# A change to a kernel

A Trainium2 kernel in raw Bass for eight cores. Each change is traced through the code before it is run; then its result is given, and at the end why.

## The inputs

From the reference program:

~~~python
D_MODEL = 1024
BATCH = 2
SEQ = 8192
DEPTH = 1
ATTN_HEADS = 8
HEAD_DIM = 64
ATTN_W = ATTN_HEADS * HEAD_DIM
MOBA_BLOCK = 256
MOBA_TOPK = 3
Q_CHUNK = 64
POOL_GROUPS = 4
POOL_GROUP_W = 128
POOL_W = POOL_GROUPS * POOL_GROUP_W
POOL_WINDOWS = (2, 4, 8, 16)
NUM_BUCKETS = 32
MAX_DISTANCE = 128
D_FF = 2816
CONV_W = 3
EPS = 1e-6
IN_W = 3 * ATTN_W + POOL_W + 2 * D_MODEL
def setup_inputs(seed: int = 0) -> dict:
    key = jax.random.key(seed)
    ks = jax.random.split(key, 20)
    L, D = DEPTH, D_MODEL
    nrm = lambda k, shape, s: jax.random.normal(k, shape, jnp.float32) * s
    return {
        "x": nrm(ks[0], (BATCH, SEQ, D), 1.0),
        "c": nrm(ks[1], (BATCH, D), 1.0),
        "ada_w": nrm(ks[2], (L, D, 6 * D), 0.1 * D ** -0.5),
        "ada_b": nrm(ks[3], (L, 6 * D), 0.02),
        "norm1_g": 1.0 + nrm(ks[4], (L, D), 0.05),
        "w_in": nrm(ks[5], (L, D, IN_W), D ** -0.5),
        "q_norm_g": 1.0 + nrm(ks[6], (L, HEAD_DIM), 0.05),
        "k_norm_g": 1.0 + nrm(ks[7], (L, HEAD_DIM), 0.05),
        "rel_bias": nrm(ks[8], (NUM_BUCKETS, ATTN_HEADS), 0.5),
        "pool_w": nrm(ks[9], (L, POOL_GROUPS, POOL_GROUP_W, POOL_GROUP_W), POOL_GROUP_W ** -0.5),
        "pool_scale": 1.0 + nrm(ks[10], (L, POOL_W), 0.1),
        "w_branch_attn": nrm(ks[11], (L, ATTN_W, D), ATTN_W ** -0.5),
        "w_branch_pool": nrm(ks[12], (L, POOL_W, D), POOL_W ** -0.5),
        "w_out": nrm(ks[13], (L, D, D), D ** -0.5),
        "norm2_g": 1.0 + nrm(ks[14], (L, D), 0.05),
        "w_up": nrm(ks[15], (L, D, 2 * D_FF), D ** -0.5),
        "conv_w": nrm(ks[16], (L, CONV_W, 2 * D_FF), CONV_W ** -0.5),
        "conv_b": nrm(ks[17], (L, 2 * D_FF), 0.02),
        "w_down": nrm(ks[18], (L, D_FF, D), D_FF ** -0.5),
    }
~~~

## The kernel

This version passes the check below. Parts that the changes do not touch are left out, as marked.

~~~python
import numpy as np
import ml_dtypes
from contextlib import ExitStack
import concourse.bass as bass
import concourse.mybir as mybir
from concourse.bass_utils import run_bass_kernel_spmd
F32 = mybir.dt.float32
BF16 = mybir.dt.bfloat16
AF = mybir.ActivationFunctionType
ALU = mybir.AluOpType
AX = mybir.AxisListType
NEG = -30000.0
# ... lines 13 to 17 left out
def build_nc():
# ... lines 19 to 56 left out
    SGS = nc.dram_tensor("SGS", [16, 128, QT], BF16, kind="Internal").ap()
# ... lines 58 to 61 left out
    with st:
        arena = st.enter_context(nc.sbuf_tensor("arena", [128, ARENA_KB * 256], F32))
        psum = st.enter_context(nc.psum_tensor("psum", [128, 4096], F32))
        a16 = arena.bitcast(BF16)
        ps16 = psum.bitcast(BF16)
        class Alloc:
# ... lines 68 to 70 left out
            def __call__(self, shape, dt, parts=128):
# ... lines 72 to 75 left out
                off = self.off
                self.off += (n * esz + 63) // 64 * 64
                assert self.off <= self.limit, (self.off, self.limit)
                base = arena if dt == F32 else a16
                v = base[0:parts, off // esz: off // esz + n]
# ... lines 81 to 85 left out
        def sem(name):
            return st.enter_context(nc.semaphore(name))
        def bank(i, n=512, parts=128, off=0):
            return psum[0:parts, i * 512 + off: i * 512 + off + n]
# ... lines 90 to 96 stand in the diff
        gk256 = G([1], F32)
        hflag = G([16], F32)
        onesb = G([2], BF16)
        negh = G([8], F32)
        kmeanT = G([8, 32], BF16)
        cT = G([8], F32)
        cact = G([8], F32)
        ada1c = G([16], F32)
        g1c = G([8], F32)
        mod1c = G([16], F32)
        G1c = G([8], F32)
        mod2c = G([32], F32)
        ada2c = G([32], F32)
        g2c = G([8], F32)
        G2c = G([8], F32)
        GM = Alloc(2.5, 26.5)
        gA = GM([17, 32], F32)
        gB = GM([17, 32], F32)
        gE = GM([17, 32], F32)
        Mf = GM([17, 96], BF16)
# ... lines 117 to 122 stand in the diff
        aacc0 = Alloc(26.5, 34.5)([2048], F32)
        T0 = Alloc(44.5, 129)
        Wqp = T0([8, 1024], BF16)
        Wkv = T0([8, 1024], BF16)
# ... lines 127 to 134 left out
        Kst = [T0([4, 512], BF16) for _ in range(2)]
        T1a = Alloc(129, 184)
        adaw = [T1a([2048], F32) for _ in range(6)]
# ... lines 138 to 146 left out
        sgst = T1c([16, 256], BF16)
# ... lines 148 to 151 left out
        TK = Alloc(205, 206)
        kms = TK([4, 32], F32)
        kmp = TK([4, 32], BF16)
# ... lines 155 to 224 left out
        win_v = win_d.rearrange("(k p) c -> p k c", p=128)
        adaw_v = adaw_d.rearrange("(k p) c -> k p c", p=128)
        KS_v = KS.rearrange("(hp two) d t -> (two d) hp t", two=2)
        QS_v = QS.rearrange("(hp two) d t -> (two d) hp t", two=2)
        VS_v = VS.rearrange("h p x -> p h x")
        SGS_v = SGS.rearrange("g p t -> p g t")
        wup_v = wup_d.rearrange("(k p) c -> p k c", p=128)
        wd_v = wdown_d.rearrange("(k p) c -> p k c", p=128)
        xoT_v = xoT_d.rearrange("(k p) t -> p k t", p=128)
        X1S_v = X1S.rearrange("(k p) t -> p k t", p=128)
# ... lines 235 to 241 stand in the diff
            if pos >= 1:
                wt = order[pos - 1]
                if wt < 56 and wt % 8 == 7:
                    waiting += [(wt // 8, gt) for gt in range(0, 16, 2)]
# ... lines 246 to 249 left out
        gate_tail = waiting + [(7, gt) for gt in range(0, 16, 2)]
        nsq_s, nsum_s, nrs0_s, nrs_s, kn_s = (sem(n) for n in ("norm_sq", "norm_sum", "norm_rs0", "norm_rs", "norm_done"))
        v_s, p_s, sg_s = (sem(n) for n in ("v_done", "p_done", "sg_done"))
        grp, last_grp = {}, {}
        freed = []
        norm_no, v_no, p_no, sg_no = {}, {}, {}, {}
# ... lines 256 to 269 left out
        for pos, wt in enumerate(order):
# ... lines 271 to 282 left out
        for pos in range(NPOS + 2):
            if pos >= 2 and order[pos - 2] < 64:
                ct_no["k", pos - 2] = len(ct_no)
            if 1 <= pos <= NPOS and (own(order[pos - 1]) or order[pos - 1] >= 64):
# ... lines 287 to 292 stand in the diff
        xt_in = [sem("xt_in%d" % i) for i in range(4)]
        const_s, idsel_s, ident_s, cact_s = (sem(n) for n in ("const", "idsel", "ident", "cact"))
        mod0_s, modmm_s, mod1_s, gq_s = (sem(n) for n in ("mod_acc", "mod_mm", "mod_cols", "gq"))
        xsq_s, xrs0_s, xrs_s, hb_s, tr_s, hT_s, hTh_s = (
            sem(n) for n in ("x_sq", "x_rs0", "x_rs", "x_scaled", "h_tr", "hT_done", "hTh_done"))
        mm_s, ctmm_s, ct_s = (sem(n) for n in ("proj_mm", "kq_tr", "kq_copied"))
        vst_out = [sem("vst_out%d" % i) for i in range(2)]
# ... lines 300 to 306 stand in the diff
                return hTs[pos % 2]
            return hTg[(wt // 8) % 2][:, :, (wt % 8 - 6) * 128:(wt % 8 - 5) * 128]
        has_q = lambda pos: own(order[pos]) or order[pos] >= 64
        tr_bank = lambda pos: 0 if pos % 2 == 0 else 7
        def sync_x(e, pos):
            wt = order[pos]
# ... lines 313 to 337 stand in the diff
                    wt = order[pos - 1]
# ... lines 339 to 341 left out
                if 2 <= pos <= NPOS + 1:
                    wt = order[pos - 2]
                    if wt < 64 and wt % 8 == 7:
                        sl = wt // 8
                        e.wait_ge(ct_s, ct_no["q", pos - 2] + 1)
                        e.dma_start(out=QS_v[:, :, sl * 256:(sl + 1) * 256], in_=Qst[sl % 2]).then_inc(qst_out[sl % 2], 16)
                    if wt == 65:
                        e.wait_ge(ct_s, ct_no["q", pos - 2] + 1)
                        e.dma_start(out=QS_v[:, :, 2048:2064], in_=Qsth).then_inc(qsth_out, 16)
                if pos >= 3:
                    wt = order[pos - 3]
                    if wt < 64 and wt % 4 == 3:
                        e.wait_ge(ct_s, ct_no["k", pos - 3] + 1)
                        e.dma_start(out=KS_v[:, :, (wt - 3) * 128:(wt + 1) * 128], in_=Kst[(wt // 4) % 2]).then_inc(kst_out[(wt // 4) % 2], 16)
                if 1 <= pos <= NPOS:
                    for sl, gt in gate_step[pos - 1]:
# ... lines 358 to 374 stand in the diff
            e.wait_ge(hb_s, pos + 1)
            if pos >= 2:
                e.wait_ge(hT_s, pos - 1)
            for k in range(8):
                tr = e.transpose(bank16(tr_bank(pos))[:, k * 128:(k + 1) * 128], hb[pos % 3][:, k * 128:(k + 1) * 128], ident_bf)
            tr.then_inc(tr_s, 1)
# ... lines 381 to 383 left out
        def tensor_gates(e, sl, gt):
            gi = grp["g", (sl, gt)]
            zb = RING[gi % 4]
            tensor_free(e, gi)
            if sl == 8:
# ... lines 389 to 392 left out
            else:
                for u in range(2):
                    for k in range(8):
                        mm = e.matmul(bank(zb, 256, off=u * 256), lhsT=Wg[:, k, (gt + u) * 128:(gt + u + 1) * 128], rhs=hTg[sl % 2][:, k, :],
                                      start=k == 0, stop=k == 7)
            mm.then_inc(mm_s, 1)
        def tensor_proj(e, kind, pos, W, col):
            gi = grp[kind, pos]
            zb = RING[gi % 4]
# ... lines 402 to 406 left out
        def tensor_tr_kq(e, kind, pos):
            n = ct_no[kind, pos]
            src = knp[pos % 3] if kind == "k" else qnp[pos % 2]
            e.wait_ge(kn_s, norm_no[kind, pos] + 1)
# ... lines 411 to 427 stand in the diff
                if pos < NPOS:
                    wt = order[pos]
                    e.wait_ge(hT_s, pos + 1)
                    if wt < 64:
                        if pos == 0:
                            e.wait_ge(Wkv_in[0], 16)
                        tensor_proj(e, "k", pos, Wkv, 0)
                        if pos == 0:
                            e.wait_ge(Wkv_in[1], 16)
                        tensor_proj(e, "v", pos, Wkv, 512)
# ... lines 438 to 445 left out
                if pos < NPOS:
                    for sl, gt in gate_step[pos]:
                        if sl == 0 and gt % 4 == 0:
                            e.wait_ge(Wg_in[gt // 4], 16)
# ... lines 450 to 455 left out
        def scalar_mod(e):
            e.wait_ge(cT_in, 16)
            e.activation(out=cact, in_=cT, func=AF.Silu).then_inc(cact_s, 1)
# ... lines 459 to 468 left out
        def scalar_nsq(e, kind, pos):
# ... lines 470 to 474 left out
            e.activation(out=sq[ni % 2], in_=bank(RING[gi % 4]), func=AF.Square).then_inc(nsq_s, 1)
        def scalar_v(e, pos):
# ... lines 477 to 482 left out
            e.copy(Vst[gv].rearrange("p h (t d) -> p h t d", d=64)[:, :, tlv, :],
                   bank(RING[gi % 4]).rearrange("p (h d) -> p h d", d=64)).then_inc(v_s, 1)
        def scalar_p(e, pos):
            wt = order[pos]
# ... lines 487 to 489 left out
            e.copy(dst, bank(RING[gi % 4])).then_inc(p_s, 1)
        def scalar_kT(e, pos):
            wt = order[pos]
            gk_, tlk = (wt // 4) % 2, wt % 4
# ... lines 494 to 500 stand in the diff
            e.wait_ge(ctmm_s, ct_no["q", pos] + 1)
            if wt < 64:
                sl, tl = wt // 8, wt % 8 - 6
                if tl == 0 and sl >= 2:
                    e.wait_ge(qst_out[sl % 2], 16 * (sl // 2))
                e.activation(out=Qst[sl % 2][:, :, tl * 128:(tl + 1) * 128], in_=bank16(4, 512).rearrange("p (h t) -> p h t", t=128),
                             func=AF.Copy, scale=gqcol).then_inc(ct_s, 1)
            else:
                g = wt - 64
                for hp in range(4):
                    a = e.activation(out=Qsth[:, hp, g * 8:(g + 1) * 8].rearrange("p (i c) -> p i c", c=2),
                                     in_=bank16(4)[:, hp * 128:(hp + 1) * 128].rearrange("p (i r) -> p i r", r=32)[:, :, 30:32],
                                     func=AF.Copy, scale=gqcol)
                a.then_inc(ct_s, 1)
        def scalar_gates(e, sl, gt):
            gi = grp["g", (sl, gt)]
            zb = RING[gi % 4]
            e.wait_ge(mm_s, gi + 1)
# ... lines 519 to 526 stand in the diff
                scalar_xsq(e, pos)
            e.wait_ge(gq_s, 2)
            for pos in range(NPOS + 2):
                if pos + 4 < NPOS:
                    scalar_xsq(e, pos + 4)
                if pos < NPOS:
                    if order[pos] < 64:
# ... lines 534 to 538 left out
                if pos >= 2 and order[pos - 2] < 64:
                    scalar_kT(e, pos - 2)
                if pos < NPOS:
                    for sl, gt in gate_step[pos]:
                        scalar_gates(e, sl, gt)
                if 1 <= pos <= NPOS and has_q(pos - 1):
                    scalar_qT(e, pos - 1)
        def scalar_gate_tail(e):
            for sl, gt in gate_tail:
                scalar_gates(e, sl, gt)
        def vector_mod(e):
# ... lines 550 to 571 stand in the diff
            e.wait_ge(mod1_s, 1)
            e.scalar_tensor_tensor(out=G1c, in0=mod1c[:, 8:16], scalar=1.0, in1=g1c, op0=ALU.add, op1=ALU.mult).then_inc(mod1_s, 1)
            e.wait_ge(mod1_s, 2)
        def vector_xscale(e, pos):
            sm = small[:, (pos % 8) * 4:(pos % 8) * 4 + 4]
            e.wait_ge(xrs_s, pos + 1)
            if pos >= 3:
                e.wait_ge(tr_s, pos - 2)
            e.tensor_scalar(out=hb[pos % 3], in0=xt[pos % 4], scalar1=sm[:, 2:3], scalar2=None, op0=ALU.mult).then_inc(hb_s, 1)
        def vector_hT(e, pos):
            wt = order[pos]
            e.wait_ge(tr_s, pos + 1)
            if not own(wt):
                if pos >= 2:
                    e.wait_ge(mm_s, last_grp[pos - 2] + 1)
                if pos in (18, 19):
                    e.wait_ge(hTh_s, pos - 17)
            elif wt >= 16:
                e.wait_ge(mm_s, grp["g", (wt // 8 - 2, 14)] + 1)
            dst = hT_of(pos)
            for k in range(8):
                v = e.tensor_scalar(out=dst[:, k, :], in0=bank16(tr_bank(pos))[:, k * 128:(k + 1) * 128], scalar1=G1c[:, k:k + 1], scalar2=mod1c[:, k:k + 1],
                                    op0=ALU.mult, op1=ALU.add)
            v.then_inc(hT_s, 1)
        def vector_nsum(e, kind, pos):
# ... lines 597 to 599 left out
            e.tensor_reduce(out=sm, in_=sq[ni % 2].rearrange("p (h d) -> p h d", d=64), axis=AX.X, op=ALU.add).then_inc(nsum_s, 1)
        def vector_nmul(e, kind, pos):
# ... lines 602 to 608 left out
            if before:
                e.wait_ge(ctmm_s, ct_no[kind, before[-1]] + 1)
            e.tensor_tensor(out=dst.rearrange("p (h d) -> p h d", d=64), in0=bank(RING[gi % 4]).rearrange("p (h d) -> p h d", d=64),
                            in1=sm.unsqueeze(2).to_broadcast([128, 8, 64]), op=ALU.mult).then_inc(kn_s, 1)
# ... lines 613 to 627 stand in the diff
                if wt >= 64:
                    g = wt - 64
# ... lines 630 to 634 left out
                    if has_q(pos):
                        vector_nmul(e, "k", pos)
# ... lines 637 to 650 stand in the diff
                e.dma_start(out=Wg[:, :, i * 512:(i + 1) * 512], in_=win_v[:, :, 2048 + i * 512:2560 + i * 512]).then_inc(Wg_in[i], 16)
        def gpsimd_xrs(e, pos):
            sm = small[:, (pos % 8) * 4:(pos % 8) * 4 + 4]
            e.wait_ge(xsq_s, pos + 1)
            e.tensor_scalar(out=sm[:, 2:3], in0=sm[:, 0:1], scalar1=1.0 / 1024.0, scalar2=EPS, op0=ALU.mult, op1=ALU.add).then_inc(xrs0_s, 1)
            e.wait_ge(xrs0_s, pos + 1)
            e.tensor_tensor(out=sm[:, 2:3], in0=sm[:, 2:3], in1=negh[:, 0:1], op=ALU.pow).then_inc(xrs_s, 1)
        def gpsimd_nrs(e, kind, pos):
# ... lines 659 to 662 left out
            e.tensor_scalar(out=b, in0=a, scalar1=1.0 / 64.0, scalar2=EPS, op0=ALU.mult, op1=ALU.add).then_inc(nrs0_s, 1)
# ... lines 664 to 673 left out
        n_norm, n_ct, n_grp, n_sg = len(norm_no), len(ct_no), len(freed), len(sg_no)
# ... lines 675 to 708 left out
        ROW_HEADS = (2, 3, 4, 5)
        ADA_PE = {33: 0, 35: 1}
# ... lines 711 to 718 stand in the diff
        tab_in = [sem("%s_in" % n) for n in ("validb", "notown", "traw", "cmask", "rb31")]
        ada_in = [sem("ada_in%d" % i) for i in range(2)]
# ... lines 721 to 732 left out
        def sync_ada(e, h, k):
# ... lines 734 to 738 left out
            e.dma_start(out=ada2[k % 2], in_=adaw_v[k, :, ADA[h] * 1024:(ADA[h] + 1) * 1024]).then_inc(ada_in[k % 2], 16)
# ... lines 740 to 747 left out
        def sync_attention(e):
            e.wait_ge(kmp_s, 1)
            kmT4 = kmeanT[0:64].rearrange("p (hp two) b -> p hp two b", two=2)
            e.dma_start(out=kmT4[:, :, 0, :], in_=kmp[0:64]).then_inc(kmt_in, 16)
            e.dma_start(out=kmT4[:, :, 1, :], in_=kmp[64:128]).then_inc(kmt_in, 16)
# ... lines 753 to 756 left out
            e.wait_ge(qsth_out, 16)
            e.wait_ge(hb_s, NPOS)
            sync_head(e, 0)
            e.wait_ge(ctmm_s, n_ct)
            for i, (dst, src) in enumerate(((validb, validb_d), (notown, notown_d), (Tnear, traw_d), (cmask, cmask_d), (rb31, rb31_d))):
# ... lines 762 to 768 stand in the diff
                if p == 3 and h < 7:
                    sync_head(e, h + 1)
# ... lines 771 to 791 left out
        def gpsimd_ada(e, h, k):
            i = h - 1
            e.wait_ge(ada_in[k % 2], 16 * (4 * i + k // 2 + 1))
            if k == 0:
                if i:
                    e.wait_ge(adamm_s, 2 * i)
                e.tensor_scalar(out=aacc, in0=ada2[0], scalar1=cact[:, 0:1], scalar2=None, op0=ALU.mult).then_inc(ada_s, 1)
            else:
                e.wait_ge(ada_s, 8 * i + k)
                e.tensor_scalar(out=adat, in0=ada2[k % 2], scalar1=cact[:, k:k + 1], scalar2=None, op0=ALU.mult).then_inc(adat_s, 1)
                e.wait_ge(adat_s, 7 * i + k)
                e.tensor_tensor(out=aacc, in0=aacc, in1=adat, op=ALU.add).then_inc(ada_s, 1)
        def gpsimd_attention(e):
            e.wait_ge(mm_s, last_grp[NPOS - 1] + 1)
            e.wait_ge(ctmm_s, n_ct)
            gpsimd_const(e, 0)
# ... lines 808 to 814 stand in the diff
            for h in range(1, 8):
# ... lines 816 to 819 left out
        def tensor_gate1(e, h, part, zb):
            hb_ = h % 2
            if part == "a":
                e.wait_ge(qa_in[hb_], 16 * (h // 2 + 1))
                if h == 0:
                    e.wait_ge(qz_s, 3)
                    e.wait_ge(kmt_in, 32)
                elif h == 1:
                    e.wait_ge(qz_s, 5)
            else:
                e.wait_ge(gv_s, GOPS * h + 1)
            for ti in (range(16) if part == "a" else (16,)):
                mm = e.matmul(bank(zb, 32, off=ti % 16 * 32), lhsT=Qaug[hb_][0:96, ti * 128:(ti + 1) * 128], rhs=kmeanT[0:96, h, :], start=True, stop=True)
            mm.then_inc(gate1_s, 1)
        def tensor_gateT(e, h, part, zb):
            e.wait_ge(gv_s, GOPS * h + 13 + "abc".index(part))
            for ti in {"a": range(8), "b": range(8, 16), "c": (16,)}[part]:
                tr = e.transpose(ps16[0:96, zb * 1024 + ti % 8 * 128:zb * 1024 + ti % 8 * 128 + 128], Mf[:, ti, :], ident_bf)
            tr.then_inc(gateT_s, 1)
        def tensor_scores(e, it):
# ... lines 840 to 843 left out
            if it["p"] == 0:
                e.wait_ge(gv_s, GOPS * (h + 1))
# ... lines 846 to 854 left out
            for i, (s, n, kind, slot, first, last) in enumerate(it["units"]):
                for ktl in range(2):
                    kt = 2 * n + ktl
# ... lines 858 to 864 left out
        def tensor_slot_free(e, h, slot):
            if slot >= 2:
                e.wait_ge(fin_s, slot - 1)
            if slot % 9 == 5 and h < 7:
                e.wait_ge(gv_s, GOPS * (h + 1) + 2)
# ... lines 870 to 910 left out
        def tensor_between(e, h, p):
# ... lines 912 to 920 left out
                    tensor_gateT(e, h + 1, part[1], out_bank(9 * h + 7))
            if h in ROW_HEADS and p in ADA_PE:
# ... lines 923 to 929 stand in the diff
            e.wait_ge(ct_s, n_ct)
            e.wait_ge(hT_s, NPOS)
# ... lines 932 to 940 left out
                tensor_between(e, it["h"], it["p"])
# ... lines 942 to 950 stand in the diff
            e.wait_ge(kn_s, n_norm)
            e.wait_ge(vst_out[0], 128)
            e.wait_ge(vst_out[1], 128)
            for it in items:
# ... lines 955 to 962 left out
                e.activation(out=pf[:, lo:n], in_=psum[:, sp * 1536 + lo:sp * 1536 + n], func=AF.Exp).then_inc(ex_s, 1)
        gmb = gm.unsqueeze(2).to_broadcast([128, 17, 32])
        def vector_gate(e, h, op, zb):
            if op in (0, 1):
                e.wait_ge(gate1_s, 2 * h + op + 1)
                if h == 0 and op == 0:
                    e.wait_ge(tab_in[0], 16)
                    e.wait_ge(hb_s, NPOS)
            elif op < 13:
                e.wait_ge(gv_s, GOPS * h + op)
            else:
                e.wait_ge(gateT_s, 3 * h + op - 12)
                if h == 1:
                    e.wait_ge(qz_s, 5)
            if op == 0:
                g = e.tensor_tensor(out=gA[:, 0:16], in0=bank(zb).rearrange("p (t n) -> p t n", n=32), in1=validb[:, 0:16], op=ALU.add)
            elif op == 1:
                g = e.tensor_tensor(out=gA[:, 16], in0=bank(zb, 32), in1=validb[:, 16], op=ALU.add)
            elif op in (2, 5, 8):
                g = e.tensor_reduce(out=gm, in_=gA if op == 2 else gB, axis=AX.X, op=ALU.max)
            elif op in (3, 6):
                g = e.tensor_tensor(out=gE, in0=gA if op == 3 else gB, in1=gmb, op=ALU.is_equal)
            elif op in (4, 7):
                g = e.scalar_tensor_tensor(out=gB, in0=gE, scalar=-2e30, in1=gA if op == 4 else gB, op0=ALU.mult, op1=ALU.add)
            elif op == 9:
                g = e.tensor_scalar(out=gm, in0=gm, scalar1=-1e29, scalar2=None, op0=ALU.max)
            elif op == 10:
                g = e.tensor_tensor(out=gE, in0=gA, in1=gmb, op=ALU.is_ge)
            elif op == 11:
                g = e.tensor_scalar(out=gE, in0=gE, scalar1=1.0, scalar2=-NEG, op0=ALU.subtract, op1=ALU.mult)
            elif op == 12:
                if h == 0:
                    e.wait_ge(tab_in[1], 16)
                    e.wait_ge(qz_s, 3)
                elif h >= 2:
                    e.wait_ge(gateT_s, 3 * h)
                g = e.tensor_tensor(out=Mf[:, :, 64:96], in0=gE, in1=notown, op=ALU.mult)
            else:
                c0, n = ((0, 1024), (1024, 1024), (2048, 128))[op - 13]
                g = e.tensor_copy(Qaug[h % 2][64:96, c0:c0 + n], ps16[64:96, zb * 1024:zb * 1024 + n])
            g.then_inc(gv_s, 1)
        def vector_fin(e, h, slot, oc, nq):
# ... lines 1005 to 1010 left out
            e.tensor_tensor(out=attnT[lo:lo + 64, h // 2, oc:oc + nq], in0=o[lo:lo + 64], in1=R[lo:lo + 64, 0:nq], op=ALU.mult).then_inc(fin_s, 1)
# ... lines 1012 to 1025 left out
        def vector_bias(e, it):
            h, sp = it["h"], it["sp"]
            if it["kind"] == "halo":
# ... lines 1029 to 1031 left out
                e.tensor_tensor(out=sf, in0=sf, in1=tn, op=ALU.add).then_inc(bias_s, 1)
                return
            for i, (s, n, kind, slot, first, last) in enumerate(it["units"]):
                bk = 3 * sp + i
                if kind == "own":
                    e.wait_ge(qk_s, it["unit0"] + i + 1)
                    e.tensor_tensor(out=bank(bk, 384, off=128), in0=bank(bk, 384, off=128), in1=Tnear[:, h, 0:384], op=ALU.add).then_inc(bias_s, 1)
                elif kind == "adj":
                    e.wait_ge(qk_s, it["unit0"] + i + 1)
                    e.tensor_tensor(out=bank(bk, 128, off=256), in0=bank(bk, 128, off=256), in1=Tnear[:, h, 256:384], op=ALU.add).then_inc(bias_s, 1)
        def vector_mod_row(e, h, c):
            i = h - 2
            e.wait_ge(adamm_s, 2 * i + c + 1)
            if i and c == 0:
# ... lines 1046 to 1057 stand in the diff
                e.scalar_tensor_tensor(out=Tnear[:, h, :], in0=Tnear[:, h, :], scalar=rb31[:, h:h + 1], in1=cmask, op0=ALU.subtract, op1=ALU.add).then_inc(tn_s, 1)
            for op in range(13, 16):
                vector_gate(e, 0, op, op - 13)
            e.wait_ge(tn_s, 8)
            behind, n_pvslot = [], 0
            for it in items:
# ... lines 1064 to 1068 left out
                if h < 7:
                    for op in GATE_DVE.get(p, ()):
                        vector_gate(e, h + 1, op, out_bank(9 * h + (5 if op < 2 else 7)))
# ... lines 1072 to 1080 left out
        for ci in (2, 3):
# ... lines 1082 to 1086 left out
        after = {}
        for ci in range(3):
# ... lines 1089 to 1092 left out
        after[25] = [("ssq", 4, 0)]
# ... lines 1094 to 1101 left out
        for kind, ci, x in mseq + [("ssq", 3, 0), ("rb", 3, 0)] + [("h2", 3, ct) for ct in range(8)]:
# ... lines 1103 to 1121 left out
        last_h2 = {0: (0, 7), 1: (1, 7), 2: (2, 7), 4: (4, 0), 3: (3, 7)}
        n_rb = sorted(rb_no, key=lambda c: rb_no[c])
# ... lines 1124 to 1130 stand in the diff
        omm_s, x1_s, sq_s, eps_s, rs_s, hi_s, hl_s, rb_s, h2f_s, h2T_s, mod2_s = (
            sem(n) for n in ("out_mm", "x1", "x1_sq", "x1_eps", "x1_rs", "rs_hi", "rs_hilo", "rs_bcast", "h2_scaled", "h2T", "mod2"))
# ... lines 1133 to 1136 left out
        def sync_merge_tables(e):
            e.wait_ge(pv_s, head_end[6])
            for i, (dst, src) in enumerate(((Am, amat_d), (AH, ah_d), (AHH, ahh_d), (pscale, pscale_d))):
                e.dma_start(out=dst, in_=src).then_inc(ptab_in, 16)
            e.wait_ge(gv_s, 8 * GOPS)
# ... lines 1142 to 1154 left out
            e.dma_start(out=sgc[b % 3][:, 0, 0:n], in_=SGS[mt, :, tok0:tok0 + n]).then_inc(sgc_in[b % 3], 16)
            e.dma_start(out=sgc[b % 3][:, 1, 0:n], in_=SGS[8 + mt, :, tok0:tok0 + n]).then_inc(sgc_in[b % 3], 16)
        def sync_xT(e, ci, p):
            q = 4 * (ci % 2) + p
            if ci >= 2:
                e.wait_ge(x1_out[q], 32)
                e.wait_ge(h2f_s, h2_no[ci - 2, 2 * p + 1] + 1)
            e.dma_start(out=xT[ci % 2][:, 2 * p:2 * p + 2, :], in_=xoT_v[:, 2 * p:2 * p + 2, ci * 512:(ci + 1) * 512]).then_inc(xT_in[q], 16)
        def sync_merge(e):
            branches = [(ci, x) for kind, ci, x in mseq if kind == "branch"]
            e.wait_ge(sgsh_out, 16)
# ... lines 1166 to 1172 left out
            e.dma_start(out=xTh, in_=xhT_d.rearrange("(k p) t -> p k t", p=128)).then_inc(xTh_in, 16)
# ... lines 1174 to 1181 left out
        def sync_x1(e, ci, p):
            e.wait_ge(x1_s, x1_no[ci, 2 * p + 1] + 1)
            e.dma_start(out=X1S_v[:, 2 * p:2 * p + 2, ci * 512:(ci + 1) * 512], in_=xT[ci % 2][:, 2 * p:2 * p + 2, :]).then_inc(x1_out[4 * (ci % 2) + p], 16)
        def tensor_pone(e, ci, g):
# ... lines 1186 to 1188 left out
            for tl in range(4):
# ... lines 1190 to 1194 left out
                else:
                    sl = ti // 2
# ... lines 1197 to 1284 left out
        def scalar_h2(e, ci, ct):
            n = h2_no[ci, ct]
            e.wait_ge(h2f_s, n + 1)
            e.activation(out=h2T[:, ct, 2 * ci:2 * ci + 2, 2:258], in_=h2f[n % 2].rearrange("p (s t) -> p s t", t=256), func=AF.Identity,
                         bias=mod2c[:, 8 + ct:9 + ct]).then_inc(h2T_s, 1)
        def scalar_merge(e):
            for kind, ci, x in mseq:
                if kind == "pone":
# ... lines 1293 to 1297 left out
                    e.copy(pooledT[x], bank(pl_bank(ci, x))).then_inc(plcp_s, 1)
# ... lines 1299 to 1305 left out
                elif kind == "phalo":
                    e.wait_ge(plmm_s, pl_no["pone", 4, 0] + 1)
                    e.wait_ge(plmm_s, pl_no["ptwo", 0, 0] + 1)
                    e.copy(pooledT[0][:, 0:64], bank(1, 64)).then_inc(plcp_s, 1)
# ... lines 1310 to 1317 left out
        def vector_mod2(e):
# ... lines 1319 to 1321 left out
            e.tensor_tensor(out=mod2c, in0=mod2c, in1=ada2c, op=ALU.add).then_inc(mod2_s, 1)
            e.wait_ge(mod2_s, 1)
            e.scalar_tensor_tensor(out=G2c, in0=mod2c[:, 16:24], scalar=1.0, in1=g2c, op0=ALU.add, op1=ALU.mult).then_inc(mod2_s, 1)
            e.wait_ge(mod2_s, 2)
        def vector_eps(e, ci):
# ... lines 1327 to 1331 left out
            e.tensor_scalar(out=rsm[0:p, 0:w], in0=bank(o_bank("ssq", ci, 0), w, p), scalar1=1.0 / 1024.0, scalar2=EPS, op0=ALU.mult, op1=ALU.add).then_inc(eps_s, 1)
# ... lines 1333 to 1341 left out
        def vector_h2(e, ci, ct):
# ... lines 1343 to 1346 left out
            if ci < 4:
                e.scalar_tensor_tensor(out=h2f[n % 2], in0=xT[ci % 2][:, ct, :], scalar=G2c[:, ct:ct + 1], in1=bank(0), op0=ALU.mult, op1=ALU.mult).then_inc(h2f_s, 1)
# ... lines 1349 to 1358 left out
        def vector_merge(e):
            vector_mod2(e)
            for kind, ci, x in mseq:
                if kind == "branch":
# ... lines 1363 to 1368 left out
                    e.tensor_tensor(out=t1[b % 2][:, 0:n], in0=bank(2 + b % 2, n), in1=sgc[b % 3][:, 0, 0:n], op=ALU.mult).then_inc(brd_s, 1)
                    e.tensor_tensor(out=t2[b % 2][:, 0:n], in0=bank(4 + b % 2, n), in1=sgc[b % 3][:, 1, 0:n], op=ALU.mult).then_inc(brd_s, 1)
                elif kind == "out":
                    n = br_cols(ci)[0]
# ... lines 1373 to 1379 stand in the diff
                elif kind == "rb":
# ... lines 1381 to 1390 left out
        def gpsimd_merge(e):
            for kind, ci, x in mseq:
                if kind == "branch":
# ... lines 1394 to 1399 left out
                    e.tensor_tensor(out=mv[:, x, :], in0=t1[b % 2][:, 0:n], in1=t2[b % 2][:, 0:n], op=ALU.add).then_inc(mg_s, 1)
# ... lines 1401 to 1424 left out
        def gpsimd_channel(e):
            e.wait_ge(brmm_s, len(br_no))
            for fp in range(3):
                gpsimd_wup(e, fp)
            gpsimd_rs(e, 3)
            e.wait_ge(h2T_s, len(h2_no))
            for i in range(8):
                e.wait_ge(x1_out[i], 48)
            for fp in range(22):
                if fp >= 1 and fp + 2 < 22:
                    gpsimd_wup(e, fp + 2)
                e.dma_start(out=Wd_row(fp), in_=wd_v[:, fp, :]).then_inc(Wd_in, 16)
                e.wait_ge(silu_s, fp + 1)
                e.wait_ge(c2_s, half_end[fp, 1] + 1)
                e.tensor_tensor(out=mT[:, fp, :].rearrange("p (s t) -> p s t", t=256), in0=sgu, in1=ub[1], op=ALU.mult).then_inc(mT_s, 1)
        def sync_channel(e):
            e.wait_ge(brmm_s, len(br_no))
            e.dma_start(out=convw, in_=convw_d).then_inc(conv_in, 16)
            e.dma_start(out=convb, in_=convb_d).then_inc(conv_in, 16)
            for i in range(8):
                e.wait_ge(x1_out[i], 48)
            e.wait_ge(mT_s, 22)
            for n in range(4):
                sync_x1l(e, n)
            for n in range(32):
                e.wait_ge(dx_s, n + 1)
                c, ct = n // 8, n % 8
                e.dma_start(out=out_d[ct * 128:(ct + 1) * 128, c * 512:(c + 1) * 512], in_=ot[n % 4]).then_inc(out_out[n % 4], 16)
# ... lines 1453 to 1456 left out
        def sync_x1l(e, n):
            c, ct = n // 8, n % 8
            e.dma_start(out=x1l[n % 4], in_=X1S_v[:, ct, c * 512:(c + 1) * 512]).then_inc(x1l_in[n % 4], 16)
# ... lines 1460 to 1496 left out
        def tensor_down(e, n, rows):
            c, ct = n // 8, n % 8
            for i in rows:
                if n == 0 and i == 20:
                    e.wait_ge(mT_s, 21)
                mm = e.matmul(bank(n % 4), lhsT=Wd_row(i)[:, ct * 128:(ct + 1) * 128], rhs=mT[:, i, c * 512:(c + 1) * 512], start=i == 0, stop=i == 21)
            if 21 in rows:
                mm.then_inc(dmm_s, 1)
        def scalar_step(e, j):
# ... lines 1506 to 1512 left out
            if which == 1 and st_ == (3 if fp == 0 else 1):
                e.wait_ge(c2_s, half_end[fp, 0] + 1)
                if fp == 0:
                    for i in range(4):
                        e.wait_ge(x1_out[i], 48)
                e.activation(out=sgu, in_=ub[0], func=AF.Silu).then_inc(silu_s, 1)
        def scalar_channel(e):
            e.wait_ge(conv_in, 32)
            for j in range(6):
                scalar_step(e, j)
                for ct in ((), (), (0, 1), (2, 3), (4, 5), (6, 7))[j]:
                    scalar_h2(e, 3, ct)
            for j in range(6, n_steps):
                scalar_step(e, j)
        def vector_step(e, j):
# ... lines 1528 to 1531 left out
            e.scalar_tensor_tensor(out=us, in0=up_banks(j, 1), scalar=convw[:, 1, f:f + 1], in1=us, op0=ALU.mult, op1=ALU.add).then_inc(c1_s, 1)
            e.wait_ge(c1_s, j + 1)
            e.scalar_tensor_tensor(out=us, in0=up_banks(j, 0), scalar=convw[:, 0, f:f + 1], in1=us, op0=ALU.mult, op1=ALU.add).then_inc(c2_s, 1)
        def vector_channel(e):
# ... lines 1536 to 1545 left out
            for n in range(32):
# ... lines 1547 to 1550 left out
                e.scalar_tensor_tensor(out=ot[n % 4], in0=bank(n % 4), scalar=mod2c[:, 24 + n % 8:25 + n % 8], in1=x1l[n % 4], op0=ALU.mult, op1=ALU.add).then_inc(dx_s, 1)
# ... lines 1552 to 1711 left out
~~~

## The check

Each version is built for the chip and then run in the instruction-level simulator with its race detector on. The run must end, and the outputs must be finite and agree with the reference within bounds. A version can fail by a data race, a semaphore race, a deadlock, NaN or inf, wrong values, a read of memory that it has not written, or a refusal by the build. The simulator fills memory that was never written with NaN and refuses most reads of bytes that still belong to an earlier tile.

## Change 1, to the kernel above

~~~diff
--- before.py
+++ after.py
@@ -90,7 +90,8 @@
         def bank16(i, n=1024, parts=128):
             return ps16[0:parts, i * 1024: i * 1024 + n]
         G = Alloc(0, 2.5)
-        ident_bf = G([128], BF16)
+        idones = G([130], BF16)
+        ident_bf = idones[:, 0:128]
         onesm = G([128], F32)
         gkcol = G([1], F32)
         gqcol = G([1], F32)
@@ -117,6 +118,7 @@
         validb = GM([17, 32], F32)
         notown = GM([17, 32], BF16)
         gm = GM([17], F32)
+        ksum = GM([4, 64], F32)
         PA = Alloc(26.5, 44.5)
         p_own = PA([NOWN, 512], BF16)
         p_halo = PA([2, 512], BF16)
@@ -235,7 +237,7 @@
         order = list(range(16)) + [64, 65] + list(range(16, 64))
         NPOS = len(order)
         own = lambda wt: wt < 64 and wt % 8 >= 6
-        RING = (1, 2, 5, 3)
+        RING = (1, 2, 6, 3)
         gate_step = []
         waiting = []
         for pos in range(NPOS):
@@ -287,6 +289,7 @@
                 ct_no["q", pos - 1] = len(ct_no)
         cT_in, g1c_in, ada1c_in, gk_in, gq_in, hflag_in = (sem(n) for n in ("cT_in", "g1c_in", "ada1c_in", "gk_in", "gq_in", "hflag_in"))
         adaw_in = [sem("adaw_in_then_x1_out%d" % i) for i in range(8)]
+        adaw2_in = [sem("adaw2_in_then_xT_in%d" % i) for i in range(8)]
         Wkv_in = [sem("Wkv_in%d" % i) for i in range(2)]
         Wqp_in = [sem("Wqp_in%d" % i) for i in range(2)]
         Wg_in = [sem("Wg_in%d" % i) for i in range(4)]
@@ -300,7 +303,8 @@
         kst_out = [sem("kst_out%d" % i) for i in range(2)]
         qst_out = [sem("qst_out%d" % i) for i in range(2)]
         k1_in = [sem("onehot_in%d" % i) for i in range(2)]
-        qsth_out, sgs_out, sgsh_out = sem("qsth_out"), sem("sgs_out"), sem("sgsh_out")
+        qsth_out, sgsh_out = sem("qsth_out"), sem("sgsh_out")
+        sgs_out = [sem("sgs_out%d" % i) for i in range(2)]
         def hT_of(pos):
             wt = order[pos]
             if not own(wt):
@@ -313,25 +317,29 @@
             if pos >= 4:
                 e.wait_ge(hb_s, pos - 3)
             e.dma_start(out=xt[pos % 4], in_=xw_v[wt] if wt < 64 else xh_d[wt - 64]).then_inc(xt_in[pos % 4], 16)
+        def sync_gates(e, sl, half):
+            e.wait_ge(sg_s, sg_no[sl, 8 * half + 6] + 1)
+            e.dma_start(out=SGS_v[:, 8 * half:8 * half + 8, sl * 256:(sl + 1) * 256], in_=sgst[:, 8 * half:8 * half + 8]).then_inc(sgs_out[half], 16)
         def sync_proj(e):
             e.dma_start(out=cT, in_=cT_d).then_inc(cT_in, 16)
-            for kt in range(8):
-                e.dma_start(out=adaw[kt], in_=adaw_v[kt, :, 0:2048]).then_inc(adaw_in[kt], 16)
-                if kt == 1:
+            for i in range(16):
+                half, kt = i // 8, i % 8
+                e.dma_start(out=adaw[kt][:, half * 1024:(half + 1) * 1024], in_=adaw_v[kt, :, half * 1024:(half + 1) * 1024]).then_inc((adaw2_in if half else adaw_in)[kt], 16)
+                if i == 2:
                     e.dma_start(out=g1c, in_=g1c_d).then_inc(g1c_in, 16)
                     e.dma_start(out=ada1c, in_=ada1c_d).then_inc(ada1c_in, 16)
                     e.dma_start(out=gkcol, in_=gkcol_d).then_inc(gk_in, 16)
                     e.dma_start(out=gqcol, in_=gqcol_d).then_inc(gq_in, 16)
                     e.dma_start(out=hflag, in_=hflag_d).then_inc(hflag_in, 16)
-                if kt >= 4:
-                    sync_x(e, kt - 4)
-            for pos in range(4, 7):
+                if i in (8, 14, 15):
+                    sync_x(e, (8, 14, 15).index(i))
+            for pos in range(3, 7):
                 sync_x(e, pos)
             for pos in range(NPOS + 3):
                 if pos + 7 < NPOS:
                     sync_x(e, pos + 7)
                 if pos == 2:
-                    e.wait_ge(mod0_s, 8)
+                    e.wait_ge(mod0_s, 16)
                     e.wait_ge(ident_s, 1)
                     e.dma_start(out=Kaug0[64:96], in_=onehot_d).then_inc(k1_in[0], 16)
                 if 1 <= pos <= NPOS:
@@ -358,17 +366,15 @@
                         if sl == 8:
                             e.wait_ge(sg_s, sg_no[8, 0] + 1)
                             e.dma_start(out=SGS_v[:, :, 2048:2064], in_=sgsh).then_inc(sgsh_out, 16)
-                        elif gt == 14:
-                            e.wait_ge(sg_s, sg_no[sl, 14] + 1)
-                            e.dma_start(out=SGS_v[:, :, sl * 256:(sl + 1) * 256], in_=sgst).then_inc(sgs_out, 16)
+                        elif gt % 8 == 6:
+                            sync_gates(e, sl, gt // 8)
         def sync_gate_tail(e):
             for sl, gt in gate_tail:
-                if gt == 14:
-                    e.wait_ge(sg_s, sg_no[sl, 14] + 1)
-                    e.dma_start(out=SGS_v[:, :, sl * 256:(sl + 1) * 256], in_=sgst).then_inc(sgs_out, 16)
-        def tensor_mod(e):
-            e.wait_ge(mod0_s, 8)
-            for ct in range(16):
+                if gt % 8 == 6:
+                    sync_gates(e, sl, gt // 8)
+        def tensor_mod(e, half):
+            e.wait_ge(mod0_s, 8 * half + 8)
+            for ct in range(8 * half, 8 * half + 8):
                 mm = e.matmul(bank(5, 1, off=ct), lhsT=aacc0[:, ct * 128:(ct + 1) * 128], rhs=onesm[:, 0:1], start=True, stop=True)
             mm.then_inc(modmm_s, 1)
         def tensor_tr_h(e, pos):
@@ -411,17 +417,18 @@
             if n >= 1:
                 e.wait_ge(ct_s, n)
             if kind == "k":
-                wt = order[pos]
                 for hp in range(4):
-                    e.matmul(psum[:, 6 * 512 + hp * 64 + wt: 6 * 512 + hp * 64 + wt + 1], lhsT=src[:, hp * 128:(hp + 1) * 128], rhs=onesb[:, 0:1],
-                             start=True, stop=True)
-            for hp in range(4):
-                tr = e.transpose(bank16(4)[:, hp * 128:(hp + 1) * 128], src[:, hp * 128:(hp + 1) * 128], ident_bf)
+                    tr = e.matmul(bank(4 + hp // 2, 129, off=hp % 2 * 129), lhsT=src[:, hp * 128:(hp + 1) * 128], rhs=idones[:, 0:129],
+                                  start=True, stop=True)
+            else:
+                for hp in range(4):
+                    tr = e.transpose(bank16(4)[:, hp * 128:(hp + 1) * 128], src[:, hp * 128:(hp + 1) * 128], ident_bf)
             tr.then_inc(ctmm_s, 1)
         def tensor_projections(e):
             e.wait_ge(ident_s, 1)
+            tensor_mod(e, 0)
             tensor_tr_h(e, 0)
-            tensor_mod(e)
+            tensor_mod(e, 1)
             for pos in range(NPOS + 2):
                 if pos + 1 < NPOS:
                     tensor_tr_h(e, pos + 1)
@@ -494,7 +501,9 @@
             e.wait_ge(ctmm_s, ct_no["k", pos] + 1)
             if tlk == 0 and wt >= 8:
                 e.wait_ge(kst_out[gk_], 16 * (wt // 8))
-            e.activation(out=Kst[gk_][:, :, tlk * 128:(tlk + 1) * 128], in_=bank16(4, 512).rearrange("p (h t) -> p h t", t=128),
+            kv = psum[:, 4 * 512:6 * 512].rearrange("p (b x) -> p b x", b=2)[:, :, 0:258].rearrange("p b (two t) -> p b two t", t=129)
+            e.copy(ksum[:, :, wt].rearrange("p (b two) -> p b two", two=2), kv[:, :, :, 128])
+            e.activation(out=Kst[gk_][:, :, tlk * 128:(tlk + 1) * 128].rearrange("p (b two) t -> p b two t", two=2), in_=kv[:, :, :, 0:128],
                          func=AF.Copy, scale=gkcol).then_inc(ct_s, 1)
         def scalar_qT(e, pos):
             wt = order[pos]
@@ -519,8 +528,8 @@
             if sl == 8:
                 e.activation(out=sgsh, in_=bank(zb, 256).rearrange("p (g t) -> p g t", t=16), func=AF.Sigmoid).then_inc(sg_s, 1)
                 return
-            if gt == 0 and sl >= 1:
-                e.wait_ge(sgs_out, 16 * sl)
+            if gt % 8 == 0 and sl >= 1:
+                e.wait_ge(sgs_out[gt // 8], 16 * sl)
             e.activation(out=sgst[:, gt:gt + 2, :], in_=bank(zb).rearrange("p (u t) -> p u t", t=256), func=AF.Sigmoid).then_inc(sg_s, 1)
         def scalar_projections(e):
             for pos in range(4):
@@ -550,22 +559,26 @@
             e.memset(onesm, 1.0).then_inc(const_s, 1)
             e.memset(identf, 1.0).then_inc(const_s, 1)
             e.memset(onesb, 1.0).then_inc(const_s, 1)
+            e.memset(idones[:, 128:130], 1.0).then_inc(const_s, 1)
             e.memset(negh, -0.5).then_inc(const_s, 1)
             e.memset(kmeanT[64:96], 0.0).then_inc(const_s, 1)
             e.wait_ge(idsel_s, 1)
             e.tensor_copy(ident_bf, identf).then_inc(ident_s, 1)
             e.wait_ge(cact_s, 1)
-            for kt in range(8):
-                e.wait_ge(adaw_in[kt], 16)
+            for i in range(16):
+                half, kt = i // 8, i % 8
+                ac, aw = aacc0[:, half * 1024:(half + 1) * 1024], adaw[kt][:, half * 1024:(half + 1) * 1024]
+                e.wait_ge((adaw2_in if half else adaw_in)[kt], 16)
                 if kt == 0:
-                    e.tensor_scalar(out=aacc0, in0=adaw[0], scalar1=cact[:, 0:1], scalar2=None, op0=ALU.mult).then_inc(mod0_s, 1)
+                    e.tensor_scalar(out=ac, in0=aw, scalar1=cact[:, 0:1], scalar2=None, op0=ALU.mult).then_inc(mod0_s, 1)
                 else:
-                    e.wait_ge(mod0_s, kt)
-                    e.scalar_tensor_tensor(out=aacc0, in0=adaw[kt], scalar=cact[:, kt:kt + 1], in1=aacc0, op0=ALU.mult, op1=ALU.add).then_inc(mod0_s, 1)
-                if kt >= 6:
-                    vector_xscale(e, kt - 6)
+                    e.wait_ge(mod0_s, i)
+                    e.scalar_tensor_tensor(out=ac, in0=aw, scalar=cact[:, kt:kt + 1], in1=ac, op0=ALU.mult, op1=ALU.add).then_inc(mod0_s, 1)
+                if i == 14:
+                    vector_xscale(e, 0)
+            vector_xscale(e, 1)
             vector_xscale(e, 2)
-            e.wait_ge(modmm_s, 1)
+            e.wait_ge(modmm_s, 2)
             e.wait_ge(ada1c_in, 16)
             e.wait_ge(g1c_in, 16)
             e.tensor_tensor(out=mod1c, in0=bank(5, 16), in1=ada1c, op=ALU.add).then_inc(mod1_s, 1)
@@ -613,15 +626,15 @@
         def vector_projections(e):
             vector_hT(e, 0)
             for pos in range(NPOS + 1):
+                if pos + 1 < NPOS:
+                    vector_hT(e, pos + 1)
+                if pos + 3 < NPOS:
+                    vector_xscale(e, pos + 3)
                 if pos >= 1:
                     if has_q(pos - 1):
                         vector_nmul(e, "q", pos - 1)
                     else:
                         vector_nmul(e, "k", pos - 1)
-                if pos + 1 < NPOS:
-                    vector_hT(e, pos + 1)
-                if pos + 3 < NPOS:
-                    vector_xscale(e, pos + 3)
                 if pos == NPOS:
                     continue
                 wt = order[pos]
@@ -637,14 +650,17 @@
                 if has_q(pos):
                     vector_nsum(e, "q", pos)
         def gpsimd_mod(e):
-            for i in range(2):
-                e.dma_start(out=Wkv[:, :, i * 512:(i + 1) * 512], in_=win_v[:, :, 512 + i * 512:1024 + i * 512]).then_inc(Wkv_in[i], 16)
-            e.wait_ge(const_s, 5)
+            e.wait_ge(const_s, 6)
             e.affine_select(out=identf, in_=identf, pattern=[[-1, 128]], compare_op=ALU.is_equal, fill=0.0, base=0,
                             channel_multiplier=1).then_inc(idsel_s, 1)
-            for pos in range(4):
+            e.wait_ge(mod0_s, 9)
+            e.dma_start(out=Wkv[:, :, 0:512], in_=win_v[:, :, 512:1024]).then_inc(Wkv_in[0], 16)
+            gpsimd_xrs(e, 0)
+            e.wait_ge(mod0_s, 14)
+            e.dma_start(out=Wkv[:, :, 512:1024], in_=win_v[:, :, 1024:1536]).then_inc(Wkv_in[1], 16)
+            for pos in range(1, 4):
                 gpsimd_xrs(e, pos)
-            e.wait_ge(mod0_s, 8)
+            e.wait_ge(mod0_s, 16)
             e.dma_start(out=Wqp[:, :, 0:512], in_=win_v[:, :, 0:512]).then_inc(Wqp_in[0], 16)
             e.dma_start(out=Wqp[:, :, 512:1024], in_=win_v[:, :, 1536:2048]).then_inc(Wqp_in[1], 16)
             for i in range(4):
@@ -711,8 +727,8 @@
         ADA_DVE = {33: 0, 37: 1}
         qk_s, bias_s, ex_s, pv_s, pvslot_s, rden_s, fin_s = (
             sem(n) for n in ("scores", "biased", "exp_done", "pv_done", "slot_summed", "rden", "attn_done"))
-        gate1_s, gv_s, gateT_s, km0_s, km1_s, kmp_s, kmt_in = (
-            sem(n) for n in ("gate_mm", "gate_dve", "gate_tr", "kms0", "kms1", "kmp", "kmt_in"))
+        gate1_s, gv_s, gateT_s, km1_s, kmp_s, kmt_in = (
+            sem(n) for n in ("gate_mm", "gate_dve", "gate_tr", "kms", "kmp", "kmt_in"))
         qa_in = [sem("qa_in%d" % i) for i in range(2)]
         ka_in = [sem("ka_in%d" % i) for i in range(2)]
         vld_in, vaug_s, v1_s, qz_s, tn_s = (sem(n) for n in ("vld_in", "vaug", "vones", "qzero", "tnear"))
@@ -762,7 +778,8 @@
                 e.dma_start(out=dst, in_=src).then_inc(tab_in[i], 16)
             sync_gate_tail(e)
             e.wait_ge(mm_s, n_grp)
-            e.wait_ge(sgs_out, 128)
+            e.wait_ge(sgs_out[0], 128)
+            e.wait_ge(sgs_out[1], 128)
             e.dma_start(out=Kaug1[64:96], in_=onehot_d).then_inc(k1_in[1], 16)
             for it in items:
                 h, p = it["h"], it["p"]
@@ -808,7 +825,8 @@
             e.memset(Mf, 0.0).then_inc(qz_s, 1)
             gpsimd_vaug(e, 0)
             e.wait_ge(mm_s, n_grp)
-            e.wait_ge(sgs_out, 128)
+            e.wait_ge(sgs_out[0], 128)
+            e.wait_ge(sgs_out[1], 128)
             e.wait_ge(vst_out[0], 128)
             e.wait_ge(vst_out[1], 128)
             gpsimd_const(e, 1)
@@ -923,7 +941,7 @@
                 tensor_ada(e, h, ADA_PE[p])
         def tensor_attention(e):
             e.wait_ge(km1_s, 1)
-            tensor_gate1(e, 0, "a", 6)
+            tensor_gate1(e, 0, "a", 5)
             tensor_gate1(e, 0, "b", 7)
             tensor_gate_tail(e)
             e.wait_ge(sg_s, n_sg)
@@ -942,9 +960,6 @@
             for it in behind:
                 tensor_pv(e, it)
         def scalar_kmean(e):
-            ksv = psum[:, 6 * 512: 6 * 512 + 256].rearrange("p (h b two) -> p h b two", h=4, two=2)
-            e.wait_ge(ctmm_s, n_ct)
-            e.copy(kms, ksv[:, :, :, 0]).then_inc(km0_s, 1)
             e.wait_ge(km1_s, 1)
             e.activation(out=kmp, in_=kms, func=AF.Copy, scale=gk256).then_inc(kmp_s, 1)
         def scalar_attention(e):
@@ -1046,12 +1061,12 @@
                 e.wait_ge(mods_out, 16 * i)
             e.tensor_copy(modrow[0:1, c * 512:(c + 1) * 512], bank(out_bank(9 * h + 6), parts=1)).then_inc(arow_s, 1)
         def vector_kmean(e):
-            ksv = psum[:, 6 * 512: 6 * 512 + 256].rearrange("p (h b two) -> p h b two", h=4, two=2)
-            e.wait_ge(km0_s, 1)
-            e.tensor_tensor(out=kms, in0=kms, in1=ksv[:, :, :, 1], op=ALU.add).then_inc(km1_s, 1)
+            ksv = ksum.rearrange("p h (b two) -> p h b two", two=2)
+            e.wait_ge(ct_s, n_ct)
+            e.tensor_tensor(out=kms, in0=ksv[:, :, :, 0], in1=ksv[:, :, :, 1], op=ALU.add).then_inc(km1_s, 1)
         def vector_attention(e):
             for op in range(13):
-                vector_gate(e, 0, op, 6 if op == 0 else 7)
+                vector_gate(e, 0, op, 5 if op == 0 else 7)
             for i in (2, 3, 4):
                 e.wait_ge(tab_in[i], 16)
             for h in range(8):
@@ -1124,7 +1139,7 @@
         Wba_in, Wbp_in, poolw_in, Wout_in = (sem(n) for n in ("Wba_in", "Wbp_in", "poolw_in", "Wout_in"))
         ptab_in = sem("ptab_in")
         sgc_in = [sem("sgc_in%d" % i) for i in range(3)]
-        xT_in = [sem("xT_in%d" % i) for i in range(8)]
+        xT_in = adaw2_in
         xTh_in = sem("xTh_in")
         x1_out = adaw_in
         plmm_s, plcp_s, brmm_s, brd_s, mg_s = (sem(n) for n in ("pool_mm", "pool_cp", "br_mm", "br_gated", "merged"))
@@ -1373,7 +1388,7 @@
                     xs_ = xbuf(ci)[:, x, :]
                     e.wait_ge(omm_s, o_no["out", ci, x] + 1)
                     if x % 2 == 0:
-                        e.wait_ge(*((xTh_in, 16) if ci == 4 else (xT_in[4 * (ci % 2) + x // 2], 16 * (ci // 2 + 1))))
+                        e.wait_ge(*((xTh_in, 16) if ci == 4 else (xT_in[4 * (ci % 2) + x // 2], 16 * (ci // 2 + 2))))
                     e.scalar_tensor_tensor(out=xs_, in0=bank(o_bank("out", ci, x), n), scalar=mod2c[:, x:x + 1], in1=xs_, op0=ALU.mult, op1=ALU.add).then_inc(x1_s, 1)
                 elif kind == "ssq":
                     vector_eps(e, ci)
~~~

### Trace

1. Hunks in order.
 - G: `idones` [130] BF16 replaces `ident_bf`, which becomes its first 128 columns.
 - GM gains `ksum` [4,64] F32.
 - RING bank 5 becomes bank 6.
 - New list `adaw2_in`; `sgs_out` becomes a list of two.
 - `sync_proj` loads adaw in 16 half rows, and x loads move later; `sync_gates` stores half of sgst.
 - `tensor_mod` is split in halves.
 - k transposes become matmuls with fp32 output, by `idones[:, 0:129]`, into banks 4 and 5.
 - `scalar_kT` copies column 128 to ksum.
 - `vector_mod` is halved; `vector_projections` puts hT and xscale before nmul.
 - `gpsimd_mod` delays Wkv.
 - gate1 "a" of head 0 moves from bank 6 to 5.
 - kmean reads ksum, and km0_s goes.
 - `xT_in = adaw2_in`, with its wait raised by 16.

2. G in bytes, limit 2560. idones 260 pads to 320, onesm 512, gkcol, gqcol, gk256, hflag, onesb and negh 384: 1216. kmeanT 512: 1728. cT, cact, ada1c, g1c, mod1c, G1c 384: 2112. mod2c and ada2c 256: 2368. g2c and G2c 128: 2496. It fits. GM: three of 2176, Mf 3264, validb 2176, notown 1088, gm 128, ksum 1024 make 14208 of 24576.

3. Does ksum share bytes with something live in the projections? It sits at byte 15744 to 16768 of each partition. The printed PA, aacc0, T0, T1a and TK all start at 26.5 KiB or above. The places of xt, hb and the last two adaw buffers are in left-out lines. Nothing printed shows an overlap; this stays open.

4. Is idones[:,128] written before the first k matmul? `e.memset(idones[:, 128:130], 1.0).then_inc(const_s, 1)` is one of six: onesm, identf, onesb, idones, negh, kmeanT. GpSimd waits `const_s, 6`, then raises idsel_s; VectorE waits idsel_s before ident_s; TensorE waits ident_s. The chain covers both parts of idones.

5. k matmul: hp 0 and 1 go to bank 4 at offsets 0 and 129, hp 2 and 3 to bank 5. Each output is 129 fp32 and ends at column 129 or 258, inside one bank. Each has start and stop, so clearing the bank's bits hurts nothing, since the Trainium skill's PSUM page says first_mm clears bits, not data. The product is src transposed, with the token sum in column 128. No bf16 PSUM output is needed.

6. Read side: `kv` takes 1024 columns as [2,512], cuts to 258, splits as [2,129]. Copy: `ksum[:, :, wt]` as [128,2,2] from `kv[:, :, :, 128]`. Activation: [128,2,2,128] on both sides. b*2+two equals hp on both. wt 0, 31 and 63 each fill one column; k numbers exist for all 64 windows, so ksum is complete. A ScalarE read may span two banks by the advanced page.

7. The copy carries no increment. Could TensorE rewrite bank 4 under it? The next tr_kq waits `ct_s` n, raised by the activation behind the copy; the Trainium skill calls ScalarE's queue strict FIFO, and the activation reads the same banks behind it. `vector_kmean` waits `ct_s, n_ct`, so ksum is also complete there. Its two inputs are SBUF views starting at partition 0.

8. Bank 5 earlier: tensor_mod writes columns 0 to 15, and VectorE reads `bank(5, 16)` after modmm_s 2. The first k matmul needs kn_s, which follows mod1c and hT. Bank 5 later: gate1 "a" waits km1_s, behind every ct_s. `vector_gate` op 0 reads 5, matching the call; scores wait gv_s for GOPS before bank 5 is reused. Bank 6: the gate tail runs through RING, and TensorE then waits `sg_s, n_sg` before attention output can use it.

9. adaw halves: i = 0 starts half 0; i = 7 waits mod0_s 7; i = 8 starts the other half of aacc0; i = 15 waits 15 and raises 16. `tensor_mod(0)` waits 8 and reads columns 0 to 1023 only, while VectorE writes 1024 to 2047. The second waits 16 and covers 8 to 15.

10. Is there a cycle at start? GpSimd's xrs(0) waits mod0_s 9, and VectorE asks for it after raising 15. xrs 1 to 3 wait 14. sync_x 0 to 3 have no hb wait; sync_x(4) waits hb_s 1, given by xscale(0). TensorE tr_h(0) lies behind mod half 0 only. It closes.

11. Reordered VectorE loop. At trip pos, hT(pos+1) needs tr_h(pos+1), behind TensorE's trip pos-1. Numbering and the scalar loop place q(pos-2) and k(pos-3) transposes in that trip; their nmul ran by VectorE's trip pos-1. For pos 18 and 19, hTh_s 1 and 2 come from trips 16 and 17, already past. For the wait on last_grp[pos-1], those projections precede the same tr_h. xscale(pos+3) needs xsq(pos+3) of ScalarE's trip pos-1, xrs(pos+3) of GpSimd's trip pos-1, and tr_h(pos), which hT(pos+1)'s wait already covers.

12. Can the ring of four block it? At a non-q window, k stays held until VectorE's next trip, after hT. Groups k, v, gate, gate fit; a third gate would need k's bank. gate_step's count is in left-out lines; eight pairs come due per eight windows, so one or two per trip is consistent. No printed line forces three.

13. sgs halves: gt 6 finishes rows 0 to 7 and gt 14 rows 8 to 15. For sl 1, gt 0 waits sgs_out[0] 16 and gt 8 waits sgs_out[1] 16. At the end each has eight stores, 128, and both waits ask for that. Every printed use is indexed.

14. Shared semaphores: adaw_in still holds 16 before x1 stores, so 32 and 48 remain right. adaw2_in holds 16, so xT for ci 0 makes 32 and for ci 2 makes 48, matching `16 * (ci // 2 + 2)`. The first 16 was observed long before the second was issued. Semaphores: eight moved, one added, km0_s removed.

15. `Kaug0[64:96]` now waits mod0_s 16, as do Wqp and Wg, so adaw's bytes are released only after the last read. Wkv waits 9 and 14, extra waits only.

16. The riskiest new access is ksum's write during the projections; its printed neighbours do not touch it, and the PSUM side closes through ct_s. The ring depth with the new VectorE order is second. Neither gives a failure on the printed lines, so a pass is forecast, with an overlay of ksum or a stall of the ring as the remaining doubts.

Verdict before the run: it passes the check (chance of passing: 73 in 100).

### Result

The version passed the check. It also gave the right result on a Trainium2 chip.

## Why change 1 passed

A near version failed with a semaphore race:

~~~text
SemaphoreRace: SP (I-60) increments semaphore 114:adaw_in_then_x1_out0 from 16 to 32 and is not ordered after DVE (I-20477)'s wait for it >= 16, which can be met by SP (I-47) (incremented it to 16) and also by this update: on hardware the wait may pass after either.
~~~

From that version to this one (the hunks that bear on the fault; 9 others are left out):

~~~diff
--- before.py
+++ after.py
@@ -290,4 +290,5 @@
         cT_in, g1c_in, ada1c_in, gk_in, gq_in, hflag_in = (sem(n) for n in ("cT_in", "g1c_in", "ada1c_in", "gk_in", "gq_in", "hflag_in"))
         adaw_in = [sem("adaw_in_then_x1_out%d" % i) for i in range(8)]
+        adaw2_in = [sem("adaw2_in_then_xT_in%d" % i) for i in range(8)]
         Wkv_in = [sem("Wkv_in%d" % i) for i in range(2)]
         Wqp_in = [sem("Wqp_in%d" % i) for i in range(2)]
@@ -324,5 +325,5 @@
             for i in range(16):
                 half, kt = i // 8, i % 8
-                e.dma_start(out=adaw[kt][:, half * 1024:(half + 1) * 1024], in_=adaw_v[kt, :, half * 1024:(half + 1) * 1024]).then_inc(adaw_in[kt], 16)
+                e.dma_start(out=adaw[kt][:, half * 1024:(half + 1) * 1024], in_=adaw_v[kt, :, half * 1024:(half + 1) * 1024]).then_inc((adaw2_in if half else adaw_in)[kt], 16)
                 if i == 2:
                     e.dma_start(out=g1c, in_=g1c_d).then_inc(g1c_in, 16)
@@ -568,5 +569,5 @@
                 half, kt = i // 8, i % 8
                 ac, aw = aacc0[:, half * 1024:(half + 1) * 1024], adaw[kt][:, half * 1024:(half + 1) * 1024]
-                e.wait_ge(adaw_in[kt], 16 * half + 16)
+                e.wait_ge((adaw2_in if half else adaw_in)[kt], 16)
                 if kt == 0:
                     e.tensor_scalar(out=ac, in0=aw, scalar1=cact[:, 0:1], scalar2=None, op0=ALU.mult).then_inc(mod0_s, 1)
@@ -1139,5 +1140,5 @@
         ptab_in = sem("ptab_in")
         sgc_in = [sem("sgc_in%d" % i) for i in range(3)]
-        xT_in = [sem("xT_in%d" % i) for i in range(8)]
+        xT_in = adaw2_in
         xTh_in = sem("xTh_in")
         x1_out = adaw_in
@@ -1388,5 +1389,5 @@
                     e.wait_ge(omm_s, o_no["out", ci, x] + 1)
                     if x % 2 == 0:
-                        e.wait_ge(*((xTh_in, 16) if ci == 4 else (xT_in[4 * (ci % 2) + x // 2], 16 * (ci // 2 + 1))))
+                        e.wait_ge(*((xTh_in, 16) if ci == 4 else (xT_in[4 * (ci % 2) + x // 2], 16 * (ci // 2 + 2))))
                     e.scalar_tensor_tensor(out=xs_, in0=bank(o_bank("out", ci, x), n), scalar=mod2c[:, x:x + 1], in1=xs_, op0=ALU.mult, op1=ALU.add).then_inc(x1_s, 1)
                 elif kind == "ssq":
~~~

The split of each `adaw` row into two loads is where the near version failed. In the near version both halves counted on `adaw_in[kt]`, and VectorE waited `16 * half + 16`.

The message names that pair for `adaw_in_then_x1_out0`: SP's I-47 raised it to 16, and I-60 raised it to 32 with nothing ordering it after DVE's wait for 16 (I-20477). Seven more adaw loads and the five small loads fall between, so I-60 is the second half of row 0.

The rule behind the message: a wait must not be meetable by another increment that is ordered neither after the wait nor after the increments the wait counted. The Trainium skill's DMA page gives the chip reason: two DMAs in flight on one semaphore can fill the count before the first has landed.

Here `(adaw2_in if half else adaw_in)[kt]` serves both the load and the wait, so each early wait of 16 has one load behind it.

Later reuse holds as well. SP issues the xT and x1 transfers only after `e.wait_ge(mod0_s, 16)` in `sync_proj`, and VectorE raises that count after all 16 adaw waits. With `xT_in = adaw2_in`, the xT counts start from 16, hence `16 * (ci // 2 + 2)`: 32 for ci 0 and 1, 48 for ci 2 and 3.

The trace in hindsight. The forecast was right. Step 14 came nearest: it counted 16, 32 and 48 correctly. Its "observed long before the second was issued" is true but was only asserted; `e.wait_ge(mod0_s, 16)` on SP closes it. Step 9 followed mod0_s through both halves and did not ask whether one half's load could meet the other half's wait, the near version's fault.

Steps 3 and 12 left ksum's neighbours and the ring depth open on left-out lines. The passing run met no overlap or stall there. Step 7 rested on FIFO order for the copy without an increment; the detector accepted it, and the chip run gave the right result.

To carry over. When one load is split into two that may both be in flight, check that no wait for the first can be met by the second's increment; when a semaphore is reused later, find what orders the new increments after the old waits, or after the increments those waits counted, and shift the later targets.
